# A change to a kernel

A Trainium2 kernel in Tile. Each change is traced through the code before it is run; then its result is given, and at the end why.

## The inputs

From the reference program:

~~~python
D_MODEL = 2048
BATCH = 1
SEQ = 256
DEPTH = 1
CONV_WIDTH = 4
CHUNK = 64
N_BRANCH = 3
BRANCH_WIDTH = D_MODEL // 2
LRU_WIDTH = BRANCH_WIDTH
LRU_BLOCKS = 16
LRU_BLOCK_DIM = LRU_WIDTH // LRU_BLOCKS
LRU_C = 8.0
GLA_HEADS = 4
GLA_DK = D_MODEL // 16
GLA_DV = BRANCH_WIDTH // GLA_HEADS
GLA_LOWRANK = 16
GLA_TAU = 16.0
DN_HEADS = 8
DN_DK = D_MODEL // 16
DN_DV = BRANCH_WIDTH // DN_HEADS
D_FF = 4 * D_MODEL
DEEPNORM_ALPHA = (2.0 * DEPTH) ** 0.25
DEEPNORM_BETA = (8.0 * DEPTH) ** -0.25
LN_EPS = 1e-5
NORM_EPS = 1e-6
IN_SPLITS = (
    LRU_WIDTH,
    LRU_WIDTH,
    GLA_HEADS * GLA_DK,
    GLA_HEADS * GLA_DK,
    GLA_HEADS * GLA_DV,
    GLA_LOWRANK,
    GLA_HEADS * GLA_DV,
    DN_HEADS * (2 * DN_DK + DN_DV),
    DN_HEADS,
    DN_HEADS,
    DN_HEADS * DN_DV,
    N_BRANCH * D_MODEL,
)
D_IN = sum(IN_SPLITS)
kernel_name = 'hybrid_rglru_gla_gdn_deepnorm'
_first_inputs = setup_inputs
_narrow_inputs = setup_inputs
~~~

The reference program's inputs, by name, type and shape:

~~~text
x: float32 [1, 256, 2048]
w_in: float32 [1, 2048, 15392]
lru_conv_w: float32 [1, 4, 1024]
lru_conv_b: float32 [1, 1024]
lru_wa: float32 [1, 16, 64, 64]
lru_ba: float32 [1, 1024]
lru_wi: float32 [1, 16, 64, 64]
lru_bi: float32 [1, 1024]
lru_lambda: float32 [1, 1024]
gla_wa2: float32 [1, 16, 512]
gla_ba2: float32 [1, 512]
gla_norm_g: float32 [1, 256]
dn_conv_w: float32 [1, 4, 3072]
dn_a_log: float32 [1, 8]
dn_dt_bias: float32 [1, 8]
dn_norm_g: float32 [1, 128]
w_branch: float32 [1, 3, 1024, 2048]
b_gate: float32 [1, 3, 2048]
w_out: float32 [1, 2048, 2048]
ln1_g: float32 [1, 2048]
ln1_b: float32 [1, 2048]
mlp_w1: float32 [1, 2048, 8192]
mlp_b1: float32 [1, 8192]
mlp_w2: float32 [1, 8192, 2048]
mlp_b2: float32 [1, 2048]
ln2_g: float32 [1, 2048]
ln2_b: float32 [1, 2048]
~~~

## The kernel

This version passes the check below. Parts that the changes do not touch are left out, as marked.

~~~python
from contextlib import ExitStack
import concourse.bass as bass
import concourse.tile as tile
from concourse import mybir
from concourse._compat import with_exitstack
F32 = mybir.dt.float32
F32R = mybir.dt.float32r
U32 = mybir.dt.uint32
AF = mybir.ActivationFunctionType
ALU = mybir.AluOpType
P = 128
D = 2048
T = 256
KT = D // P
NT = T // P
FF = 4 * D
W = D // 2
ALPHA = 2.0 ** 0.25
LN_EPS = 1e-5
NORM_EPS = 1e-6
GELU_C = 0.7978845608028654
C_LRU_W = 0
C_LRU_B = C_LRU_W + 32
C_LRU_BA = C_LRU_B + 8
C_LRU_BI = C_LRU_BA + 8
C_DN_W = C_LRU_BI + 8
C_BA2 = C_DN_W + 96
C_GLA_G = C_BA2 + 4
C_DN_G = C_GLA_G + 2
# ... lines 30 to 32 left out
C_DTB = C_BB1 + 16
C_SGN = C_DTB + 1
NPAR = C_SGN + 1
K_ID = 0
K_U = 128
K_SL = 256
K_GM = 384
K_M1 = 512
K_M2 = 640
K_ONE = 768
K_SCAN = 896
NCON = K_SCAN + 256
L_LAM = 0
L_ALOG = 8
NLAT = 9
R_ALR = 0
R_B = 32
R_A = 64
@with_exitstack
def trunk_kernel(ctx, tc, xw, xtok, par, lat, con, wab, wa2, wB, wV, wR, wZ, wG, wBr, wO, w1, w2a, w2b, rows, bg, out):
    nc = tc.nc
    ve, sc, te, gp = nc.vector, nc.scalar, nc.tensor, nc.gpsimd
    const = ctx.enter_context(tc.tile_pool(name="const", bufs=1))
    big = ctx.enter_context(tc.tile_pool(name="big", bufs=1))
    wp = ctx.enter_context(tc.tile_pool(name="wp", bufs=3))
    b4 = ctx.enter_context(tc.tile_pool(name="b4", bufs=23))
    sm = ctx.enter_context(tc.tile_pool(name="sm", bufs=3))
    ps = ctx.enter_context(tc.tile_pool(name="ps", bufs=4, space=bass.MemoryType.PSUM))
    dr = ctx.enter_context(tc.tile_pool(name="dr", bufs=2, space=bass.MemoryType.DRAM))
    def mm_tile(name):
        return ps.tile([P, 512], F32, tag="mm", name=name)
    def mx_tile(name):
        return ps.tile([P, 512], F32, tag="mx", name=name)
    def b4_tile(name, shape, dt=F32):
        return b4.tile(shape, dt, tag="b4", name=name)
    def t2_tile(name, shape, dt=F32):
        return sm.tile(shape, dt, tag="t2", name=name, bufs=8)
    def t1_tile(name, shape, dt=F32):
        return sm.tile(shape, dt, tag="t1", name=name, bufs=7)
    def split(raw, hi, lo):
        i1 = sc.copy(hi, raw)
        i2 = ve.tensor_tensor(lo, raw, hi.bitcast(F32), ALU.subtract)
        return i1, i2
    def pairs(name):
        t = [big.tile([P, 8, 2, T], F32R, tag="xx", name=f"{name}{i}", bufs=2) for i in range(2)]
        return t, [v[:, :, 0, :] for v in t], [v[:, :, 1, :] for v in t]
    xx, xh, xl = pairs("xx")
    class Job:
        def __init__(self, src, nk, mm, evac):
            self.src, self.nk, self.mm, self.evac = src, nk, mm, evac
    def load(job):
        job.raw = wp.tile([P, job.nk, P], F32, tag="raw", name="raw")
        nc.sync.dma_start(job.raw, job.src)
    def prep(job, keep=False):
        job.hi, job.lo = [], []
        for a in range(0, job.nk, 8):
            if keep:
                hi, lo = b4_tile("hik", [P, 8, P], F32R), b4_tile("lok", [P, 8, P], F32R)
            else:
                hi = wp.tile([P, 8, P], F32R, tag="hi", name="hi")
                lo = wp.tile([P, 8, P], F32R, tag="lo", name="lo")
            split(job.raw[:, a:a + 8, :], hi, lo)
            job.hi.append(hi)
            job.lo.append(lo)
    def flat(v):
        return v.rearrange("p a t -> p (a t)")
    def mmB(acc, job, r, part, start, stop):
        hi, lo = job.hi[part], job.lo[part]
        for k in range(8):
            te.matmul(acc, lhsT=hi[:, k, :], rhs=flat(r[:, k]), start=start and k == 0, stop=False)
        for k in range(8):
            te.matmul(acc[:, :T], lhsT=lo[:, k, :], rhs=r[:, k, 0, :], start=False, stop=stop and k == 7)
    def both(acc, dst=None):
        s = dst if dst is not None else t1_tile("sum", [P, T])
        sc.copy(s, acc[:, T:])
        ve.tensor_tensor(s, acc[:, :T], s, ALU.add)
        return s
    def jobB(src, evac, r=None):
        r = r or xx
        job = Job(src, 8 * len(r), None, None)
        def mm():
            acc = mm_tile("accB")
            n = len(r)
            for i in range(n):
                mmB(acc, job, r[i], i, i == 0, i == n - 1)
            evac(acc)
        job.mm = mm
        return job
    live = []
    def pump(dve, act):
        for gen in list(live):
            while dve > 0 and act > 0:
                try:
                    c = next(gen)
                except StopIteration:
                    live.remove(gen)
                    break
                if c is None:
                    break
                dve -= c[0]
                act -= c[1]
    def finish():
        while live:
            pump(1e9, 1e9)
# ... lines 137 to 145 left out
    pt = const.tile([P, NPAR], F32, name="pt")
# ... lines 147 to 161 left out
    ct = const.tile([P, NCON], F32, name="ct")
    lt = const.tile([P, NLAT], F32, name="lt")
    wa2_sb = const.tile([16, 512], F32, name="wa2_sb")
    wab_sb = [b4_tile(f"wab{i}", [P, 8, P]) for i in range(2)]
    def load_consts():
        nc.sync.dma_start(ct, con)
        nc.sync.dma_start(lt, lat)
        nc.sync.dma_start(wa2_sb, wa2)
        ve.tensor_copy(SLr, SL)
        ve.tensor_copy(ONEr, ONE)
    def load_wab():
        for i in range(2):
            nc.sync.dma_start(wab_sb[i], wab[:, 8 * i:8 * i + 8, :])
    ident = ct[:, K_ID:K_ID + P]
    U = ct[:, K_U:K_U + P]
    SL = ct[:, K_SL:K_SL + P]
    GM = ct[:, K_GM:K_GM + P].bitcast(U32)
    M1 = ct[:, K_M1:K_M1 + P]
    M2 = ct[:, K_M2:K_M2 + P]
    ONE = ct[:, K_ONE:K_ONE + P]
    SCAN = ct[:, K_SCAN:K_SCAN + 256]
    def col(c):
        return pt[:, c:c + 1]
    SLr = const.tile([P, P], F32R, name="SLr")
    ONEr = const.tile([P, P], F32R, name="ONEr")
    eps = const.tile([P, 4], F32, name="eps")
    gp.memset(eps[:, 0:1], 4 * NORM_EPS)
    gp.memset(eps[:, 1:2], NORM_EPS)
    gp.memset(eps[:, 2:3], 512 * NORM_EPS)
    gp.memset(eps[:, 3:4], LN_EPS)
    g4 = const.tile([P, 3], F32, name="g4")
    ve.tensor_scalar(g4, pt[:, C_GLA_G:C_GLA_G + 3], 0.25, None, ALU.mult)
    zs = const.tile([P, T], F32, name="zs")
    gtok = const.tile([P, NT, 8], F32, name="gtok")
    btok = const.tile([P, NT, 8], F32, name="btok")
    egr0 = const.tile([P, 8], F32, name="egr0")
    egc1 = const.tile([P, 8], F32, name="egc1")
    negc1 = const.tile([P, 8], F32, name="negc1")
    sp8 = const.tile([P, 8], F32, name="sp8")
    gk = []
    def evac_small(acc):
        ve.tensor_scalar(zs, both(acc), col(C_DTB), col(C_SGN), ALU.add, ALU.mult)
        live.append(gen_small())
    def gen_small():
        zg = b4_tile("zg", [P, 4, T])
        ge = b4_tile("ge", [P, 4, T])
        gu = b4_tile("gu", [P, 4, T])
        gr = b4_tile("gr", [P, 4, T])
        yield None
        for hp in range(2):
# ... lines 212 to 216 left out
            for j in range(2):
                h = 2 * hp + j
                ve.tensor_scalar(zg[:, h, :], p[:, j * T:(j + 1) * T], col(C_BA2 + h), None, ALU.add)
        lz = t1_tile("lz", [P, T])
        le = t1_tile("le", [P, T])
        lu = t1_tile("lu", [P, T])
        lr = t1_tile("lr", [P, T])
        lw = sm.tile([P, 5, 8], F32, tag="lw", name="lw", bufs=1)
        ve.tensor_copy(lz, zs)
        ve.tensor_copy(lw[:, 0, :], lt[:, L_LAM:L_LAM + 8])
        sets = [(zg, ge, gu, gr), (lz, le, lu, lr), (lw[:, 0, :], lw[:, 1, :], lw[:, 2, :], lw[:, 3, :])]
        for z, e, u, r in sets:
            ve.scalar_tensor_tensor(e, z, -1.0, z, ALU.mult, ALU.max)
        for z, e, u, r in sets:
            sc.activation(e, e, AF.Exp, scale=-1.0)
        acol = sm.tile([P, 1], F32, tag="acol", name="acol", bufs=1)
        sc.activation(acol, lt[:, L_ALOG:L_ALOG + 1], AF.Exp)
        ve.tensor_copy(lw[:, 4, :], lw[:, 1, :])
        for z, e, u, r in sets:
            ve.tensor_scalar(u, e, 1.0, None, ALU.add)
            ve.scalar_tensor_tensor(e, u, 1.0, e, ALU.subtract, ALU.subtract)
        yield (2, 1)
        for z, e, u, r in sets:
            sc.activation(u, u, AF.Ln)
        for z, e, u, r in sets:
            sc.activation(r, u, AF.Exp, scale=-1.0)
        yield (0, 2)
        for z, e, u, r in sets[::-1]:
            ve.tensor_tensor(e, e, r, ALU.mult)
            ve.tensor_tensor(u, u, e, ALU.subtract)
            if z is not zg and z is not lz:
                ve.tensor_tensor(u, u, lw[:, 4, :], ALU.min)
            ve.scalar_tensor_tensor(z, z, 0.0, u, ALU.min, ALU.subtract)
            yield (1.5, 0)
        ve.tensor_scalar(sp8, lw[:, 0, :], 8.0, None, ALU.mult)
        gk.append(zg)
        wt = lr
        sc.activation(wt, lz, AF.Exp)
        ve.tensor_scalar(wt[R_A:R_A + 32, :], lz[R_A:R_A + 32, :], acol[R_A:R_A + 32, :], None, ALU.mult)
        yield None
        p = mx_tile("p_bg")
        for tt in range(NT):
            te.transpose(p[:, tt * P:(tt + 1) * P], wt[:, tt * P:(tt + 1) * P], ident)
        pv = p[:, :T].rearrange("p (t c) -> p t c", c=P)
        ve.tensor_copy(btok, pv[:, :, R_B:R_B + 8])
        ve.tensor_copy(gtok, pv[:, :, R_A:R_A + 8])
# ... lines 263 to 266 left out
        te.matmul(p2[:, 8:16], lhsT=U, rhs=gtok[:, 1, :], start=True, stop=True)
        sc.activation(egr0, p2[:, 0:8], AF.Exp)
        sc.activation(egc1, p2[:, 8:16], AF.Exp)
        ve.tensor_scalar(negc1, egc1, -1.0, None, ALU.mult)
        yield (1.5, 1.5)
        for h in range(4):
            ve.tensor_tensor_scan(ge[:, h, :], SCAN, zg[:, h, :], 0.0, ALU.mult, ALU.add)
        yield (1.6, 0)
        sc.activation(gu, ge, AF.Exp, scale=1.0 / 16)
        sc.activation(gr, ge, AF.Exp, scale=-1.0 / 16)
        gev = ge.rearrange("p h (c t) -> p (h c) t", t=64)
        zgv = zg.rearrange("p h (c t) -> p (h c) t", t=64)
        ve.tensor_tensor(zgv, gev[:, :, 63:64].to_broadcast([P, 16, 64]), gev, ALU.subtract)
        sc.activation(zg, zg, AF.Exp, scale=1.0 / 16)
        gla["eb"], gla["enb"], gla["ekd"] = gu, gr, zg
        yield (1.2, 3)
    def to_branch(src, hi, lo):
        sc.copy(hi, src)
        ve.tensor_tensor(lo, src, hi.bitcast(F32), ALU.subtract)
    def to_branch_scaled(src, g, hi, lo):
        sc.activation(hi, src, AF.Copy, scale=g)
        ve.scalar_tensor_tensor(lo, src, g, hi.bitcast(F32), ALU.mult, ALU.subtract)
    yh = {}
    yl = {}
    def y_alloc(b):
        yh[b] = [b4_tile(f"yh{b}_{i}", [P, 4, T], F32R) for i in range(2)]
        yl[b] = [b4_tile(f"yl{b}_{i}", [P, 4, T], F32R) for i in range(2)]
    lru = {}
    def conv(acc, dst, c0, bias=None):
        if bias is None:
            sc.activation(dst, acc, AF.Copy, scale=col(c0 + 3))
        else:
            sc.activation(dst, acc, AF.Identity, scale=col(c0 + 3), bias=bias)
        for s in range(1, 4):
            ve.scalar_tensor_tensor(dst[:, s:], acc[:, :T - s], col(c0 + 3 - s), dst[:, s:], ALU.mult, ALU.add)
    def evac_lru_x(k):
        def f(acc):
            if k % 4 == 0:
                lru["xc", k // 4] = b4_tile("xc", [P, 4, T])
            conv(both(acc), lru["xc", k // 4][:, k % 4, :], C_LRU_W + 4 * k, col(C_LRU_B + k))
        return f
    def evac_lru_y(k):
        def f(acc):
            if k % 4 == 0:
                lru["y", k // 4] = b4_tile("yb", [P, 4, T])
            both(acc, lru["y", k // 4][:, k % 4, :])
            if k % 4 == 3:
                live.append(gen_lru(k // 4))
        return f
    def gen_lru(hf):
        xc, yb = lru["xc", hf], lru["y", hf]
        R = b4_tile("lruR", [P, 4, T])
        I = b4_tile("lruI", [P, 4, T])
        A = b4_tile("lruA", [P, 4, T])
        H = b4_tile("lruH", [P, 4, T])
# ... lines 322 to 335 left out
        sc.activation(H, H, AF.Tanh, scale=GELU_C)
# ... lines 337 to 347 left out
        sc.activation(R, R, AF.Sqrt, scale=-1.0)
# ... lines 349 to 362 left out
    def evac_gla_q(h):
        def f(acc):
            if h == 0:
                gla["qe"] = b4_tile("qe", [P, 4, T])
            ve.scalar_tensor_tensor(gla["qe"][:, h, :], both(acc), P ** -0.5, gla["eb"][:, h, :], ALU.mult, ALU.mult)
        return f
    def evac_gla_k(h):
        def f(acc):
            if h == 0:
                gla["ke"] = b4_tile("ke", [P, 4, T])
                gla["kd"] = b4_tile("kd", [P, 4, T])
            acc = both(acc)
            ve.tensor_tensor(gla["ke"][:, h, :], acc, gla["enb"][:, h, :], ALU.mult)
            ve.tensor_tensor(gla["kd"][:, h, :], acc, gla["ekd"][:, h, :], ALU.mult)
        return f
    def silu2(acc, dst, use_act=True):
        t = t1_tile("th", [P, T])
        sc.activation(t, acc, AF.Tanh, scale=0.5)
        ve.scalar_tensor_tensor(dst, t, 1.0, acc, ALU.add, ALU.mult)
    def jobs_tok(src, nkg, rows_of, evac, nm):
        accs = []
        jobs = []
        for kg in range(nkg):
            job = Job(src[kg], 16, None, None)
            def mm(job=job, kg=kg):
                if kg == 0:
                    accs.extend(mm_tile(nm) for _ in range(NT))
                for k4 in range(4):
                    k = 4 * kg + k4
                    hi = job.hi[k4 // 2].rearrange("p k c -> p (k c)")[:, (k4 % 2) * 512:(k4 % 2) * 512 + 512]
                    lo = job.lo[k4 // 2].rearrange("p k c -> p (k c)")[:, (k4 % 2) * 512:(k4 % 2) * 512 + 512]
                    rh, rl = rows_of(k)
                    for tt in range(NT):
                        sh, sl = rh[:, tt * P:(tt + 1) * P], rl[:, tt * P:(tt + 1) * P]
                        te.matmul(accs[tt], lhsT=sh, rhs=hi, start=k == 0, stop=False)
                        te.matmul(accs[tt], lhsT=sl, rhs=hi, start=False, stop=False)
                        te.matmul(accs[tt], lhsT=sh, rhs=lo, start=False, stop=k == 4 * nkg - 1)
                if kg == nkg - 1:
                    for tt in range(NT):
                        evac(tt, accs[tt])
# ... lines 403 to 405 left out
    def x_rows(k):
        return xh[k // 8][:, k % 8, :], xl[k // 8][:, k % 8, :]
    def evac_gla_v(nh):
        def f(tt, acc):
            if nh == 0:
                gla["v", tt] = b4_tile(f"v{tt}", [P, 4, 256])
            (sc.copy if tt else ve.tensor_copy)(
                gla["v", tt].rearrange("p h c -> p (h c)")[:, nh * 512:(nh + 1) * 512], acc)
        return f
    def evac_silu(dic, nm, nh, after=None):
        def f(tt, acc):
            if nh == 0:
                dic[nm, tt] = b4_tile(nm, [P, 1024])
            t = t2_tile("th", [P, 512])
            sc.activation(t, acc, AF.Tanh, scale=0.5)
            ve.scalar_tensor_tensor(dic[nm, tt][:, nh * 512:(nh + 1) * 512], t, 1.0, acc, ALU.add, ALU.mult)
            if nh == 1 and tt == NT - 1 and after:
                live.append(after())
        return f
    def gen_gla():
        yield None
        qe, ke, kd, eb = gla["qe"], gla["ke"], gla["kd"], gla["eb"]
        ss = sm.tile([P, NT, 4], F32, tag="gss", name="gss", bufs=1)
        rs = sm.tile([P, NT, 4], F32, tag="grs", name="grs", bufs=1)
# ... lines 430 to 432 left out
        for tt in range(NT):
# ... lines 434 to 449 left out
        SS = [b4_tile(f"gS{c}", [P, 4, 256]) for c in range(3)]
        for hp in range(2):
            S = {c + 1: SS[c][:, 2 * hp:2 * hp + 2, :] for c in range(3)}
# ... lines 453 to 469 left out
        for hp in range(2):
            S = {c + 1: SS[c][:, 2 * hp:2 * hp + 2, :] for c in range(3)}
# ... lines 472 to 494 left out
        sc.activation(rs, ss, AF.Ln, scale=1.0 / 256, bias=eps[:, 1:2])
        sc.activation(rs, rs, AF.Exp, scale=-0.5)
# ... lines 497 to 515 left out
        def f(acc):
            k = {"q": 0, "k": 8, "v": 16}[kind] + h
            c = t1_tile("cv", [P, T])
            conv(both(acc), c, C_DN_W + 4 * k)
            if kind == "v":
                if h == 0:
                    for tt in range(NT):
                        dn["v"][tt] = b4_tile(f"dv{tt}", [P, 8, P])
                if h % 4 == 0:
                    dn["vc"] = b4_tile("vc", [P, 4, T])
                silu2(c, dn["vc"][:, h % 4, :])
                if h % 4 == 3:
                    live.append(gen_dn_v(h // 4, dn["vc"]))
            else:
                if kind == "k" and h % 2 == 0:
                    dn["qk"][h // 2] = b4_tile(f"qk{h // 2}", [P, 2, 2, T])
                silu2(c, dn["qk"][h // 2][:, h % 2, 0 if kind == "k" else 1, :])
                if kind == "q" and h % 4 == 3:
                    live.append(gen_dn_norm(h // 4))
        return f
    def gen_dn_v(g, vc):
        yield None
        for jp in range(2):
            p = mx_tile("p_v")
            for j in range(2):
                for tt in range(NT):
                    te.transpose(p[:, tt * T + j * P:tt * T + j * P + P], vc[:, 2 * jp + j, tt * P:(tt + 1) * P], ident)
            h = 4 * g + 2 * jp
            for tt in range(NT):
                sc.copy(dn["v"][tt].rearrange("p h c -> p (h c)")[:, h * P:(h + 2) * P], p[:, tt * T:(tt + 1) * T])
            yield (0, 1)
        dn["nv"] = g + 1
# ... lines 548 to 575 left out
    def gen_dn():
        def qkv(h):
            return dn["qk"][h // 2][:, h % 2, :, :]
        ss = sm.tile([P, NT, 8], F32, tag="dss", name="dss", bufs=1)
        rs = sm.tile([P, NT, 8], F32, tag="drs", name="drs", bufs=1)
        o = {}
        quad = lambda p: p.rearrange("p (h c) -> p h c", c=P)
        for tt in range(NT):
            tok = slice(tt * P, (tt + 1) * P)
            M = b4_tile("dM", [P, 8, P])
            PT = b4_tile("dPT", [P, 8, P])
            for g in range(2):
# ... lines 588 to 597 left out
                E = t2_tile("E", [P, 4, P])
                sc.activation(E.rearrange("p h c -> p (h c)"), p, AF.Exp)
                EU = t2_tile("EU", [P, 4, P])
# ... lines 601 to 614 left out
            md = dr.tile([P, 8, 32], F32, tag="md", name="md")
# ... lines 616 to 621 left out
            X = b4_tile("X", [32, 32, 32])
# ... lines 623 to 636 left out
            for src, nm in ((X, "xd"), (mb, "xtd")):
                t = dr.tile([32, 8, 4, 32], F32, tag=nm, name=nm)
# ... lines 639 to 642 left out
            DT = b4_tile("dDT", [P, 8, P])
# ... lines 644 to 699 left out
            if tt == 0:
                kg = b4_tile("kg", [P, 8, P])
# ... lines 702 to 708 left out
                S = b4_tile("dS", [P, 8, P])
# ... lines 710 to 731 left out
            for g in range(2):
# ... lines 733 to 737 left out
                vn[g] = t2_tile("vn", [P, 4, P])
                ve.tensor_tensor(vn[g], quad(p), btok[:, tt, hs].unsqueeze(2).to_broadcast([P, 4, P]), ALU.mult)
                yield (.7, 0)
            yield None
            for g in range(2):
# ... lines 743 to 748 left out
                if tt == 0:
                    sc.copy(ov, p)
                    p = mx_tile("p_S")
                    for j in range(4):
                        te.matmul(p[:, j * P:(j + 1) * P], lhsT=kg[:, 4 * g + j, :], rhs=vn[g][:, j, :],
                                  start=True, stop=True)
                    sc.copy(S[:, hs, :].rearrange("p h c -> p (h c)"), p)
                    yield (0, 1.2)
                else:
                    ve.tensor_tensor(ov, ov, p, ALU.add)
                    yield (.6, 0)
                for j in range(4):
# ... lines 761 to 763 left out
                yield (0, 1.2)
        sc.activation(rs, ss, AF.Ln, scale=1.0 / P, bias=eps[:, 2:3])
        sc.activation(rs, rs, AF.Exp, scale=-0.5)
        y_alloc(2)
        for tt in range(NT):
            ve.tensor_tensor(o[tt], o[tt], rs[:, tt, :].unsqueeze(2).to_broadcast([P, 8, P]), ALU.mult)
            yield (1.1, 0)
            ov = o[tt].rearrange("p h c -> p (h c)")
# ... lines 772 to 783 left out
            yield (1, .9)
    mg = {}
    mh, ml = [], []
    gates = {}
    def load_bg(b, cb):
        t = sm.tile([P, 512], F32, tag="bg", name="bgrow", bufs=1)
        gp.dma_start(t, bg[b:b + 1, cb * 512:(cb + 1) * 512].to_broadcast([P, 512]))
        gates["row"] = t
    def evac_gate(b, cb):
        def f(tt, acc):
            t = t2_tile("gate", [P, 512])
            ve.tensor_tensor(t, acc, gates["row"], ALU.add)
            sc.activation(t, t, AF.Tanh, scale=0.5)
            gates[tt] = t
        return f
    def evac_branch(b, cb):
        def f(tt, acc):
            if b == 0 and cb % 2 == 0:
                mg[tt, cb // 2] = b4_tile(f"mg{tt}", [P, 1024])
            m = mg[tt, cb // 2][:, (cb % 2) * 512:(cb % 2) * 512 + 512]
            t = gates.pop(tt)
            if b == 0:
                ve.scalar_tensor_tensor(m, t, 1.0, acc, ALU.add, ALU.mult)
                return
            ve.scalar_tensor_tensor(t, t, 1.0, acc, ALU.add, ALU.mult)
            gp.tensor_tensor(m, m, t, ALU.add)
            if b == 2 and tt == NT - 1:
                live.append(gen_merged(cb))
        return f
    def gen_merged(cb):
        mh.append(b4_tile(f"mh{cb}", [P, 4, T], F32R))
        ml.append(b4_tile(f"ml{cb}", [P, 4, T], F32R))
        yield None
        for kp in range(2):
            p = mx_tile("p_m")
            for a in range(2):
                c = (cb % 2) * 512 + (2 * kp + a) * P
                for tt in range(NT):
                    te.transpose(p[:, a * T + tt * P:a * T + (tt + 1) * P], mg[tt, cb // 2][:, c:c + P], ident)
            pv = p.rearrange("p (a t) -> p a t", a=2)
            hi, lo = mh[cb][:, 2 * kp:2 * kp + 2, :], ml[cb][:, 2 * kp:2 * kp + 2, :]
            sc.copy(hi, pv)
            ve.tensor_tensor(lo, pv, hi.bitcast(F32), ALU.subtract)
            yield (.7, .7)
    xt = {}
    st = {}
    def jobs_out():
        accs = {}
        jobs = []
        for cb in range(4):
            for kg in range(4):
                job = Job(wO[cb, kg], 16, None, None)
                def mm(job=job, cb=cb, kg=kg):
                    pieces = [(0, 512)] if cb < 3 else [(0, 256), (256, 512)]
                    if kg == 0:
                        for a, b in pieces:
                            for tt in range(NT):
                                accs[cb, a, tt] = mm_tile("accO")
                    def one(k4, a, b, tt):
                        k = 4 * kg + k4
                        o = (k4 % 2) * 512
                        hi = job.hi[k4 // 2].rearrange("p k c -> p (k c)")[:, o + a:o + b]
                        lo = job.lo[k4 // 2].rearrange("p k c -> p (k c)")[:, o + a:o + b]
                        sh = mh[k // 4][:, k % 4, tt * P:(tt + 1) * P]
                        sl = ml[k // 4][:, k % 4, tt * P:(tt + 1) * P]
                        t = accs[cb, a, tt][:, :b - a]
                        te.matmul(t, lhsT=sh, rhs=hi, start=k == 0, stop=False)
                        te.matmul(t, lhsT=sl, rhs=hi, start=False, stop=False)
                        te.matmul(t, lhsT=sh, rhs=lo, start=False, stop=k == KT - 1)
                    def done(a, b, tt):
                        v = xt[tt, cb // 2][:, (cb % 2) * 512 + a:(cb % 2) * 512 + b]
                        ve.scalar_tensor_tensor(v, v, ALPHA, accs[cb, a, tt][:, :b - a], ALU.mult, ALU.add)
                        for c in range(a, b, 256):
                            ve.bn_stats(st[tt][:, 2 * cb + c // 256, :], v[:, c - a:c - a + 256])
                    if kg < 3:
                        for k4 in range(4):
                            for a, b in pieces:
                                for tt in range(NT):
                                    one(k4, a, b, tt)
                    else:
                        for tt in range(NT):
                            for a, b in pieces:
                                for k4 in range(4):
                                    one(k4, a, b, tt)
                                done(a, b, tt)
                job.mm = mm
                jobs.append(job)
        return jobs
    mv_ins = {}
    def norm_stats(tt):
        mv = sm.tile([P, 5], F32, tag="mv", name="mv", bufs=2)
        mv_ins[tt] = ve.bn_aggr(mv[:, 0:2], st[tt].rearrange("p a b -> p (a b)"))
        sc.activation(mv[:, 2:3], mv[:, 1:2], AF.Sqrt, bias=eps[:, 3:4])
        ve.reciprocal(mv[:, 3:4], mv[:, 2:3])
        ve.scalar_tensor_tensor(mv[:, 4:5], mv[:, 0:1], -1.0, mv[:, 3:4], ALU.mult, ALU.mult)
        return mv
# ... lines 880 to 883 left out
    for hf in range(2):
        for k in range(4):
            if 4 * hf + k >= G0 - 1:
                jobs.append(jobB(wB[1 + 4 * hf + k], evac_lru_x(4 * hf + k)))
        for k in range(4):
            jobs.append(jobB(wB[9 + 4 * hf + k], evac_lru_y(4 * hf + k)))
    for h in range(4):
        jobs.append(jobB(wB[17 + h], evac_gla_q(h)))
    for h in range(4):
        jobs.append(jobB(wB[21 + h], evac_gla_k(h)))
    for nh in range(2):
        jobs += jobs_tok(wV[nh], 4, x_rows, evac_gla_v(nh), "accV")
    for nh in range(2):
        jobs += jobs_tok(wR[nh], 4, x_rows, evac_silu(gla, "r", nh, gen_gla), "accR")
    for h in range(8):
        jobs.append(jobB(wB[25 + 8 + h], evac_dn("k", h)))
        jobs.append(jobB(wB[25 + h], evac_dn("q", h)))
    for h in range(8):
        jobs.append(jobB(wB[25 + 16 + h], evac_dn("v", h)))
    def y_rows(b):
        return lambda k: (yh[b][k // 4][:, k % 4, :], yl[b][k // 4][:, k % 4, :])
    hooks = {}
    for b in range(3):
        for cb in range(4):
            hooks[len(jobs)] = lambda b=b, cb=cb: load_bg(b, cb)
            jobs += jobs_tok(wG[b, cb], 4, x_rows, evac_gate(b, cb), "accG")
            if (b, cb) == (2, 0):
                hooks[len(jobs)] = finish
            jobs += jobs_tok(wBr[b, cb], 2, y_rows(b), evac_branch(b, cb), "accY")
        if b == 0:
            for nh in range(2):
                jobs += jobs_tok(wZ[nh], 4, x_rows, evac_silu(dn, "dz", nh), "accZ")
    n_mix = len(jobs)
    jobs += jobs_out()
    def run_jobs(js, hooks=()):
        for i, job in enumerate(js):
            for nxt in js[i:i + 2]:
                if not hasattr(nxt, "raw"):
                    load(nxt)
                    getattr(nxt, "prep", lambda: prep(nxt))()
            if i in hooks:
                hooks[i]()
            job.mm()
            if job.nk == 16:
                pump(2.0, 2.2)
            else:
                pump(0.6, 1.0)
    def before_out():
        dummy = sm.tile([P, 1], F32, tag="dummy", name="dummy", bufs=1)
        sc.activation(dummy, gates["row"][:, 0:1], AF.Sqrt, scale=0.0, bias=eps[:, 3:4])
        for tt in range(NT):
            st[tt] = sm.tile([P, 8, 6], F32, tag="bn", name="bn", bufs=2)
            for i in range(2):
                xt[tt, i] = b4_tile(f"xt{tt}{i}", [P, 1024])
                nc.sync.dma_start(xt[tt, i], xtok[tt * P:(tt + 1) * P, i * 1024:(i + 1) * 1024])
    xx1, x1h, x1l = pairs("xx1")
    h = []
    def evac_h(c):
        def f(acc):
            if c % 4 == 0:
                h.append(b4_tile(f"h{c // 4}", [P, 4, T]))
            t = t1_tile("hr", [P, T])
            sc.activation(t, acc[:, T:], AF.Identity, bias=col(C_B1 + c))
            ve.tensor_tensor(t, acc[:, :T], t, ALU.add)
            ve.scalar_tensor_tensor(h[c // 4][:, c % 4, :], t, 0.0, t, ALU.max, ALU.mult)
        return f
    G = 3
    js = [jobB(w1[c], evac_h(c), xx1) for c in range(FF // P)]
    def prep_first():
        live.append(gen_first())
    def gen_first():
        for a, job in enumerate(js[:G]):
            load(job)
            job.hk, job.lk = [], []
            for i in range(2):
                n, mk = (4, t2_tile) if (a, i) == (0, 0) else (8, b4_tile)
                for c in range(8 * i, 8 * i + 8, n):
                    hi, lo = mk("hi1", [P, n, P], F32R), mk("lo1", [P, n, P], F32R)
                    split(job.raw[:, c:c + n, :], hi, lo)
                    job.hk += [hi[:, k, :] for k in range(n)]
                    job.lk += [lo[:, k, :] for k in range(n)]
                    yield (.15 * n, .12 * n)
# ... lines 966 to 970 left out
    for q in range(4):
        for tt in range(NT):
# ... lines 973 to 977 left out
        for kp in range(2):
            p = mx_tile("p_x1")
            for a in range(2):
                k = 4 * q + 2 * kp + a
                for tt in range(NT):
                    te.transpose(p[:, a * T + tt * P:a * T + (tt + 1) * P],
                                 xt[tt, q // 2][:, (k % 8) * P:(k % 8 + 1) * P], ident)
            for a in range(2):
                k = 4 * q + 2 * kp + a
                t = t1_tile("x1t", [P, T])
                if k % 4 == 3:
                    sc.activation(t, p[:, a * T:(a + 1) * T], AF.Identity, scale=col(C_G1 + k), bias=col(C_BB1 + k))
                else:
                    ve.tensor_scalar(t, p[:, a * T:(a + 1) * T], col(C_G1 + k), col(C_BB1 + k), ALU.mult, ALU.add)
                i_act, i_dve = split(t, x1h[k // 8][:, k % 8, :], x1l[k // 8][:, k % 8, :])
            for a in range(2):
                k = 4 * q + 2 * kp + a
                for m in range(G):
                    hi, lo = js[m].hk[k], js[m].lk[k]
                    te.matmul(acc[m], lhsT=hi, rhs=flat(xx1[k // 8][:, k % 8]), start=k == 0, stop=False)
                    te.matmul(acc[m][:, :T], lhsT=lo, rhs=x1h[k // 8][:, k % 8, :], start=False, stop=k == KT - 1)
        if q == 1:
            load(js[G])
            with tc.issue_after(i_act.ins), tc.issue_after(i_dve.ins):
                prep(js[G])
    for a in range(G):
        evac_h(a)(acc[a])
    rb = {}
    def row(i, nm):
        t = []
        for j in range(2):
            r = b4_tile(f"{nm}{j}", [P, 1024])
            nc.gpsimd.dma_start(r, rows[i:i + 1, j * 1024:(j + 1) * 1024].to_broadcast([P, 1024]))
            t.append(r)
        return t
    def gen_res():
        g, b = row(0, "r_g1"), row(1, "r_b1")
        for tt in range(NT):
            for i in range(2):
                ve.tensor_tensor(xt[tt, i], xt[tt, i], g[i], ALU.mult)
                yield (1.1, 0)
                ve.tensor_tensor(xt[tt, i], xt[tt, i], b[i], ALU.add)
                yield (1.1, 0)
        b2 = row(2, "r_b2")
        for tt in range(NT):
            for i in range(2):
                ve.scalar_tensor_tensor(xt[tt, i], xt[tt, i], ALPHA, b2[i], ALU.mult, ALU.add)
                yield (1.1, 0)
    live.append(gen_res())
    NK2 = FF // P
    def prep_m2(job, kper):
        prep(job, job.keep)
        job.h = {}
        n, mk = (4, b4_tile) if job.keep else (2, t2_tile)
        for k in range(job.k0, job.k0 + kper, n):
            hh, hl = mk("hh", [P, n, T], F32R), mk("hl", [P, n, T], F32R)
            split(h[k // 4][:, k % 4:k % 4 + n, :], hh, hl)
            for a in range(n):
                job.h[k + a] = hh[:, a, :], hl[:, a, :]
    NDEF = 2
    late = []
    def finals(tt, m):
        for i in range(2):
            for c in range(2):
                cs = slice(c * 512, (c + 1) * 512)
                v = xt[tt, i][:, cs]
                eng = nc.sync
                if i == 0 and c < tt:
                    sc.activation(v, v, AF.Identity, scale=m[:, 3:4], bias=m[:, 4:5])
                    gp.tensor_tensor(v, v, rb["g"][i][:, cs], ALU.mult)
                    gp.tensor_tensor(v, v, rb["b"][i][:, cs], ALU.add)
                    eng = nc.scalar
                else:
                    with ExitStack() as behind:
                        if (tt, i, c) == (0, 1, 1):
                            behind.enter_context(tc.issue_after(mv_ins[1].ins))
                        ve.scalar_tensor_tensor(v, v, m[:, 0:1], rb["g"][i][:, cs], ALU.subtract, ALU.mult)
                        ve.scalar_tensor_tensor(v, v, m[:, 3:4], rb["b"][i][:, cs], ALU.mult, ALU.add)
                eng.dma_start(out[tt * P:(tt + 1) * P, i * 1024 + c * 512:i * 1024 + (c + 1) * 512], v)
    def jobs_m2(src, c0, ncol, pieces, mk):
        kper = 2048 // ncol
        accs = {}
        jobs = []
        def done(a, b, tt):
            v = xt[tt, c0 // 1024][:, c0 % 1024 + a:c0 % 1024 + b]
            ve.tensor_tensor(v, accs[a, tt][:, :b - a], v, ALU.add)
            for c in range(c0 + a, c0 + b, 256):
                ve.bn_stats(st[tt][:, c // 256, :], xt[tt, c0 // 1024][:, c % 1024:c % 1024 + 256])
        def gen_done():
            for a, b in pieces:
                for tt in range(NT):
                    done(a, b, tt)
                    yield (1.3, 0)
        for kg in range(NK2 // kper):
            job = Job(src[kg], 16, None, None)
            job.k0 = kg * kper
            job.keep = c0 + ncol == D and kg >= NK2 // kper - NDEF
            job.prep = lambda job=job: prep_m2(job, kper)
            def mm(job=job, kg=kg):
                if kg == 0:
                    for a, b in pieces:
                        for tt in range(NT):
                            accs[a, tt] = mk("accM")
                def one(kk, a, b, tt):
                    k = job.k0 + kk
                    o = kk * ncol
                    hi = job.hi[o // 1024].rearrange("p k c -> p (k c)")[:, o % 1024 + a:o % 1024 + b]
                    lo = job.lo[o // 1024].rearrange("p k c -> p (k c)")[:, o % 1024 + a:o % 1024 + b]
                    sh, sl = [t[:, tt * P:(tt + 1) * P] for t in job.h[k]]
                    t = accs[a, tt][:, :b - a]
                    te.matmul(t, lhsT=sh, rhs=hi, start=k == 0, stop=False)
                    te.matmul(t, lhsT=sl, rhs=hi, start=False, stop=False)
                    te.matmul(t, lhsT=sh, rhs=lo, start=False, stop=k == NK2 - 1)
                last = kg == NK2 // kper - 1
                if c0 + ncol == D and kg >= NK2 // kper - NDEF:
                    for a, b in pieces:
                        for kk in range(kper):
                            one(kk, a, b, 0)
                    late.append(one)
                    if last:
                        for a, b in pieces:
                            done(a, b, 0)
                        m0 = norm_stats(0)
                        for a, b in pieces:
                            for f in late:
                                for kk in range(kper):
                                    f(kk, a, b, 1)
                            done(a, b, 1)
                        m1 = norm_stats(1)
                        finals(0, m0)
                        finals(1, m1)
                    return
                for kk in range(kper):
                    for a, b in pieces:
                        for tt in range(NT):
                            one(kk, a, b, tt)
                if last:
                    live.append(gen_done())
            job.mm = mm
            jobs.append(job)
        return jobs
    def new_stats():
        for tt in range(NT):
            st[tt] = sm.tile([P, 8, 6], F32, tag="bn", name="bn", bufs=2)
    j2 = jobs_m2(w2a, 0, 1024, [(0, 512), (512, 1024)], mx_tile)
    j2 += jobs_m2(w2b[0], 1024, 512, [(0, 512)], mm_tile)
    j2 += jobs_m2(w2b[1], 1536, 512, [(0, 256), (256, 512)], mx_tile)
    n1 = len(js) - G
    run_jobs(js[G:] + j2, {n1 - 1: finish, n1: new_stats,
                           n1 + len(j2) - 9: lambda: rb.update(g=row(3, "r_g2"), b=row(4, "r_bb2"))})
def lay_out(inputs):
    import numpy as np
    f = {k: np.asarray(v) for k, v in inputs.items()}
    f = {k: v[0] for k, v in f.items()}
    z = np.zeros
    def tiles(w):
        k, n = w.shape
        return np.ascontiguousarray(w.reshape(k // P, P, n // P, P).transpose(2, 1, 0, 3))
    def blocks(w, nk, nc_):
        k, n = w.shape
        return np.ascontiguousarray(
            w.reshape(k // P // nk, nk, P, n // nc_, nc_).transpose(3, 0, 2, 1, 4)
        ).reshape(n // nc_, k // P // nk, P, 16, P)
# ... lines 1141 to 1148 left out
    small[:, R_A:R_A + 8] = da
    wB = np.concatenate([tiles(t) for t in (small, lx, ly, gq, gk, qkv)], 0)
    wG = np.stack([blocks(gl[:, b * D:(b + 1) * D], 4, 512) for b in range(3)], 0)
    wBr = np.stack([blocks(f["w_branch"][b], 4, 512) for b in range(3)], 0)
    def ch(v):
        return v.reshape(-1, P).T
    def cw(v):
        return v.reshape(4, -1, P).transpose(2, 1, 0).reshape(P, -1)
    par = z((P, NPAR), np.float32)
    def put(c, v):
        par[:, c:c + v.shape[1]] = v
    put(C_LRU_W, cw(f["lru_conv_w"]))
    put(C_LRU_B, ch(f["lru_conv_b"]))
# ... lines 1162 to 1169 left out
    put(C_BB1, ch(f["ln1_b"]))
    par[R_A:R_A + 8, C_DTB] = f["dn_dt_bias"]
    lat = z((P, NLAT), np.float32)
    lat[:, L_LAM:L_LAM + 8] = ch(f["lru_lambda"])
    lat[R_A:R_A + 8, L_ALOG] = f["dn_a_log"]
    par[:, C_SGN] = 1.0
    par[R_A:R_A + 32, C_SGN] = -1.0
    con = z((P, NCON), np.float32)
    i = np.arange(P)
    r, c = i[:, None], i[None, :]
    con[:, K_ID:K_ID + P] = r == c
    con[:, K_U:K_U + P] = r <= c
    con[:, K_SL:K_SL + P] = r > c
    con[:, K_GM:K_GM + P] = (r <= c) & (r // 64 == c // 64)
    con[:, K_M1:K_M1 + P] = (r // 32 % 2 == 1) & (c // 32 == r // 32 - 1)
    con[:, K_M2:K_M2 + P] = (r >= 64) & (c < 64)
    con[:, K_ONE:K_ONE + P] = 1.0
    con[:, K_SCAN:K_SCAN + 256] = (np.arange(256) % 64 != 0)[None, :]
    wab = z((P, 16, P), np.float32)
    for s, nm in ((0, "lru_wa"), (8, "lru_wi")):
        for b in range(16):
            o = 64 * (b % 2)
            wab[o:o + 64, s + b // 2, o:o + 64] = f[nm][b]
    rows = np.stack([f["ln1_g"], f["ln1_b"], f["mlp_b2"], f["ln2_g"], f["ln2_b"]], 0)
    return dict(
        xw=np.ascontiguousarray(np.concatenate(
            [x.T.reshape(KT, P, T).transpose(1, 0, 2)] + [wB[t] for t in range(4)], 2)),
        xtok=np.ascontiguousarray(x), par=par, lat=lat, con=con, wab=wab,
        wa2=np.ascontiguousarray(f["gla_wa2"]), wB=wB, wV=blocks(gv, 4, 512), wR=blocks(gr, 4, 512), wZ=blocks(dz, 4, 512),
        wG=wG, wBr=wBr, bg=np.ascontiguousarray(f["b_gate"]),
        wO=blocks(f["w_out"], 4, 512), w1=tiles(f["mlp_w1"]), w2a=blocks(f["mlp_w2"][:, :1024], 2, 1024)[0],
        w2b=blocks(f["mlp_w2"][:, 1024:], 4, 512), rows=rows)
def kernel(**inputs):
    import concourse.bacc as _bacc
    from concourse.bass_utils import run_bass_kernel_spmd as _run
    nc = _bacc.Bacc("TRN2", target_bir_lowering=False, num_devices=1)
    arrays, args = {}, {}
    for name, a in lay_out(inputs).items():
        arrays[f"in_{name}_dram"] = a
        args[name] = nc.dram_tensor(f"in_{name}_dram", a.shape, mybir.dt.from_np(a.dtype), kind="ExternalInput").ap()
    args["out"] = nc.dram_tensor("out_0_dram", (T, D), F32, kind="ExternalOutput").ap()
    with tile.TileContext(nc) as tc:
        trunk_kernel(tc, **args)
    r = _run(nc, [arrays], core_ids=[0])
    return r.results[0]["out_0_dram"].reshape(1, T, D)
~~~

## The check

Each version is built for the chip and then run in the instruction-level simulator with its race detector on. The run must end, and the outputs must be finite and agree with the reference within bounds. A version can fail by a data race, a semaphore race, a deadlock, NaN or inf, wrong values, a read of memory that it has not written, or a refusal by the build. The simulator fills memory that was never written with NaN and refuses most reads of bytes that still belong to an earlier tile. Tile gives a tile its slot at its first write; tiles of one tag take their slots in the order in which the code first writes them, while other ready work may be reordered; a deadlock over slots is found when the kernel is built. The race detector takes semaphore waits and drains, with what follows from them, as order. Queue order serves between TensorE's matmuls and transposes, except in the row-tile case below; on another engine it does not order a compute instruction's write after an earlier compute instruction's read, whatever the distance. It also counts as data races, when nothing orders them, two engines on one PSUM bank and 32-partition quadrant, reads included; two matmuls from different row tiles of one tiling mode into one bank and quadrant; and two Pool instructions in which different Q7 cores both read or both write the same 16 partitions, the cores being counted from each operand's start partition. A wait on an engine's compute instruction covers its earlier compute instructions. Most reads of SBUF or PSUM bytes last written under another tensor's name are refused, padding included.

## Change 1, to the kernel above

~~~diff
--- before.py
+++ after.py
@@ -49,7 +49,7 @@
 R_B = 32
 R_A = 64
 @with_exitstack
-def trunk_kernel(ctx, tc, xw, xtok, par, lat, con, wab, wa2, wB, wV, wR, wZ, wG, wBr, wO, w1, w2a, w2b, rows, bg, out):
+def trunk_kernel(ctx, tc, xw, xtok, par, lat, con, wab, wa2, wB, wV, wR, wZ, wG, wBr, wO, w1, w2, rows, bg, out):
     nc = tc.nc
     ve, sc, te, gp = nc.vector, nc.scalar, nc.tensor, nc.gpsimd
     const = ctx.enter_context(tc.tile_pool(name="const", bufs=1))
@@ -236,11 +236,15 @@
             ve.tensor_scalar(u, e, 1.0, None, ALU.add)
             ve.scalar_tensor_tensor(e, u, 1.0, e, ALU.subtract, ALU.subtract)
         yield (2, 1)
+        ln = sc.activation(gu, gu, AF.Ln)
+        for z, e, u, r in sets[1:]:
+            with tc.issue_after(ln.ins):
+                ln = sc.activation(u, u, AF.Ln)
         for z, e, u, r in sets:
-            sc.activation(u, u, AF.Ln)
-        for z, e, u, r in sets:
-            sc.activation(r, u, AF.Exp, scale=-1.0)
+            with tc.issue_after(ln.ins):
+                sc.activation(r, u, AF.Exp, scale=-1.0)
         yield (0, 2)
+        yield None
         for z, e, u, r in sets[::-1]:
             ve.tensor_tensor(e, e, r, ALU.mult)
             ve.tensor_tensor(u, u, e, ALU.subtract)
@@ -253,6 +257,7 @@
         wt = lr
         sc.activation(wt, lz, AF.Exp)
         ve.tensor_scalar(wt[R_A:R_A + 32, :], lz[R_A:R_A + 32, :], acol[R_A:R_A + 32, :], None, ALU.mult)
+        yield None
         yield None
         p = mx_tile("p_bg")
         for tt in range(NT):
@@ -787,7 +792,7 @@
     gates = {}
     def load_bg(b, cb):
         t = sm.tile([P, 512], F32, tag="bg", name="bgrow", bufs=1)
-        gp.dma_start(t, bg[b:b + 1, cb * 512:(cb + 1) * 512].to_broadcast([P, 512]))
+        nc.sync.dma_start(t, bg[b:b + 1, cb * 512:(cb + 1) * 512].to_broadcast([P, 512]))
         gates["row"] = t
     def evac_gate(b, cb):
         def f(tt, acc):
@@ -834,11 +839,9 @@
             for kg in range(4):
                 job = Job(wO[cb, kg], 16, None, None)
                 def mm(job=job, cb=cb, kg=kg):
-                    pieces = [(0, 512)] if cb < 3 else [(0, 256), (256, 512)]
                     if kg == 0:
-                        for a, b in pieces:
-                            for tt in range(NT):
-                                accs[cb, a, tt] = mm_tile("accO")
+                        for tt in range(NT):
+                            accs[cb, tt] = mm_tile("accO")
                     def one(k4, a, b, tt):
                         k = 4 * kg + k4
                         o = (k4 % 2) * 512
@@ -846,23 +849,22 @@
                         lo = job.lo[k4 // 2].rearrange("p k c -> p (k c)")[:, o + a:o + b]
                         sh = mh[k // 4][:, k % 4, tt * P:(tt + 1) * P]
                         sl = ml[k // 4][:, k % 4, tt * P:(tt + 1) * P]
-                        t = accs[cb, a, tt][:, :b - a]
+                        t = accs[cb, tt][:, a:b]
                         te.matmul(t, lhsT=sh, rhs=hi, start=k == 0, stop=False)
                         te.matmul(t, lhsT=sl, rhs=hi, start=False, stop=False)
-                        te.matmul(t, lhsT=sh, rhs=lo, start=False, stop=k == KT - 1)
+                        te.matmul(t, lhsT=sh, rhs=lo, start=False, stop=k == KT - 1 and b == 512)
                     def done(a, b, tt):
                         v = xt[tt, cb // 2][:, (cb % 2) * 512 + a:(cb % 2) * 512 + b]
-                        ve.scalar_tensor_tensor(v, v, ALPHA, accs[cb, a, tt][:, :b - a], ALU.mult, ALU.add)
+                        ve.scalar_tensor_tensor(v, v, ALPHA, accs[cb, tt][:, a:b], ALU.mult, ALU.add)
                         for c in range(a, b, 256):
                             ve.bn_stats(st[tt][:, 2 * cb + c // 256, :], v[:, c - a:c - a + 256])
                     if kg < 3:
                         for k4 in range(4):
-                            for a, b in pieces:
-                                for tt in range(NT):
-                                    one(k4, a, b, tt)
+                            for tt in range(NT):
+                                one(k4, 0, 512, tt)
                     else:
                         for tt in range(NT):
-                            for a, b in pieces:
+                            for a, b in [(0, 512)]:
                                 for k4 in range(4):
                                     one(k4, a, b, tt)
                                 done(a, b, tt)
@@ -1025,89 +1027,80 @@
                 yield (1.1, 0)
     live.append(gen_res())
     NK2 = FF // P
-    def prep_m2(job, kper):
+    KPER = 2
+    def prep_m2(job):
         prep(job, job.keep)
         job.h = {}
-        n, mk = (4, b4_tile) if job.keep else (2, t2_tile)
-        for k in range(job.k0, job.k0 + kper, n):
-            hh, hl = mk("hh", [P, n, T], F32R), mk("hl", [P, n, T], F32R)
-            split(h[k // 4][:, k % 4:k % 4 + n, :], hh, hl)
-            for a in range(n):
-                job.h[k + a] = hh[:, a, :], hl[:, a, :]
-    NDEF = 2
+        hh, hl = t2_tile("hh", [P, KPER, T], F32R), t2_tile("hl", [P, KPER, T], F32R)
+        split(h[job.k0 // 4][:, job.k0 % 4:job.k0 % 4 + KPER, :], hh, hl)
+        for a in range(KPER):
+            job.h[job.k0 + a] = hh[:, a, :], hl[:, a, :]
+    NDEF = 3
     late = []
     def finals(tt, m):
         for i in range(2):
             for c in range(2):
                 cs = slice(c * 512, (c + 1) * 512)
                 v = xt[tt, i][:, cs]
-                eng = nc.sync
-                if i == 0 and c < tt:
-                    sc.activation(v, v, AF.Identity, scale=m[:, 3:4], bias=m[:, 4:5])
-                    gp.tensor_tensor(v, v, rb["g"][i][:, cs], ALU.mult)
-                    gp.tensor_tensor(v, v, rb["b"][i][:, cs], ALU.add)
-                    eng = nc.scalar
-                else:
-                    with ExitStack() as behind:
-                        if (tt, i, c) == (0, 1, 1):
-                            behind.enter_context(tc.issue_after(mv_ins[1].ins))
-                        ve.scalar_tensor_tensor(v, v, m[:, 0:1], rb["g"][i][:, cs], ALU.subtract, ALU.mult)
-                        ve.scalar_tensor_tensor(v, v, m[:, 3:4], rb["b"][i][:, cs], ALU.mult, ALU.add)
-                eng.dma_start(out[tt * P:(tt + 1) * P, i * 1024 + c * 512:i * 1024 + (c + 1) * 512], v)
-    def jobs_m2(src, c0, ncol, pieces, mk):
-        kper = 2048 // ncol
+                with ExitStack() as behind:
+                    if (tt, i, c) == (0, 1, 1):
+                        behind.enter_context(tc.issue_after(mv_ins[1].ins))
+                    ve.scalar_tensor_tensor(v, v, m[:, 0:1], rb["g"][i][:, cs], ALU.subtract, ALU.mult)
+                    ve.scalar_tensor_tensor(v, v, m[:, 3:4], rb["b"][i][:, cs], ALU.mult, ALU.add)
+                nc.sync.dma_start(out[tt * P:(tt + 1) * P, i * 1024 + c * 512:i * 1024 + (c + 1) * 512], v)
+    def jobs_m2(src, half, mk):
         accs = {}
         jobs = []
+        pieces = [(0, 512), (512, 1024)]
         def done(a, b, tt):
-            v = xt[tt, c0 // 1024][:, c0 % 1024 + a:c0 % 1024 + b]
-            ve.tensor_tensor(v, accs[a, tt][:, :b - a], v, ALU.add)
-            for c in range(c0 + a, c0 + b, 256):
-                ve.bn_stats(st[tt][:, c // 256, :], xt[tt, c0 // 1024][:, c % 1024:c % 1024 + 256])
+            v = xt[tt, half][:, a:b]
+            ve.tensor_tensor(v, accs[a // 512, tt][:, a % 512:a % 512 + b - a], v, ALU.add)
+            for c in range(a, b, 256):
+                ve.bn_stats(st[tt][:, 4 * half + c // 256, :], xt[tt, half][:, c:c + 256])
         def gen_done():
             for a, b in pieces:
                 for tt in range(NT):
                     done(a, b, tt)
-                    yield (1.3, 0)
-        for kg in range(NK2 // kper):
+                    yield (1.6, 0)
+        for kg in range(NK2 // KPER):
             job = Job(src[kg], 16, None, None)
-            job.k0 = kg * kper
-            job.keep = c0 + ncol == D and kg >= NK2 // kper - NDEF
-            job.prep = lambda job=job: prep_m2(job, kper)
+            job.k0 = kg * KPER
+            job.keep = half == 1 and kg >= NK2 // KPER - NDEF
+            job.prep = lambda job=job: prep_m2(job)
             def mm(job=job, kg=kg):
                 if kg == 0:
                     for a, b in pieces:
                         for tt in range(NT):
-                            accs[a, tt] = mk("accM")
+                            accs[a // 512, tt] = mk("accM")
                 def one(kk, a, b, tt):
                     k = job.k0 + kk
-                    o = kk * ncol
-                    hi = job.hi[o // 1024].rearrange("p k c -> p (k c)")[:, o % 1024 + a:o % 1024 + b]
-                    lo = job.lo[o // 1024].rearrange("p k c -> p (k c)")[:, o % 1024 + a:o % 1024 + b]
+                    hi = job.hi[kk].rearrange("p k c -> p (k c)")[:, a:b]
+                    lo = job.lo[kk].rearrange("p k c -> p (k c)")[:, a:b]
                     sh, sl = [t[:, tt * P:(tt + 1) * P] for t in job.h[k]]
-                    t = accs[a, tt][:, :b - a]
+                    t = accs[a // 512, tt][:, a % 512:a % 512 + b - a]
                     te.matmul(t, lhsT=sh, rhs=hi, start=k == 0, stop=False)
                     te.matmul(t, lhsT=sl, rhs=hi, start=False, stop=False)
-                    te.matmul(t, lhsT=sh, rhs=lo, start=False, stop=k == NK2 - 1)
-                last = kg == NK2 // kper - 1
-                if c0 + ncol == D and kg >= NK2 // kper - NDEF:
+                    te.matmul(t, lhsT=sh, rhs=lo, start=False, stop=k == NK2 - 1 and b % 512 == 0)
+                last = kg == NK2 // KPER - 1
+                if job.keep:
                     for a, b in pieces:
-                        for kk in range(kper):
+                        for kk in range(KPER):
                             one(kk, a, b, 0)
+                        if last:
+                            done(a, b, 0)
                     late.append(one)
                     if last:
-                        for a, b in pieces:
-                            done(a, b, 0)
                         m0 = norm_stats(0)
                         for a, b in pieces:
                             for f in late:
-                                for kk in range(kper):
+                                for kk in range(KPER):
                                     f(kk, a, b, 1)
                             done(a, b, 1)
                         m1 = norm_stats(1)
                         finals(0, m0)
                         finals(1, m1)
                     return
-                for kk in range(kper):
+                for kk in range(KPER):
                     for a, b in pieces:
                         for tt in range(NT):
                             one(kk, a, b, tt)
@@ -1119,9 +1112,7 @@
     def new_stats():
         for tt in range(NT):
             st[tt] = sm.tile([P, 8, 6], F32, tag="bn", name="bn", bufs=2)
-    j2 = jobs_m2(w2a, 0, 1024, [(0, 512), (512, 1024)], mx_tile)
-    j2 += jobs_m2(w2b[0], 1024, 512, [(0, 512)], mm_tile)
-    j2 += jobs_m2(w2b[1], 1536, 512, [(0, 256), (256, 512)], mx_tile)
+    j2 = jobs_m2(w2[0], 0, mx_tile) + jobs_m2(w2[1], 1, mm_tile)
     n1 = len(js) - G
     run_jobs(js[G:] + j2, {n1 - 1: finish, n1: new_stats,
                            n1 + len(j2) - 9: lambda: rb.update(g=row(3, "r_g2"), b=row(4, "r_bb2"))})
@@ -1197,8 +1188,7 @@
         xtok=np.ascontiguousarray(x), par=par, lat=lat, con=con, wab=wab,
         wa2=np.ascontiguousarray(f["gla_wa2"]), wB=wB, wV=blocks(gv, 4, 512), wR=blocks(gr, 4, 512), wZ=blocks(dz, 4, 512),
         wG=wG, wBr=wBr, bg=np.ascontiguousarray(f["b_gate"]),
-        wO=blocks(f["w_out"], 4, 512), w1=tiles(f["mlp_w1"]), w2a=blocks(f["mlp_w2"][:, :1024], 2, 1024)[0],
-        w2b=blocks(f["mlp_w2"][:, 1024:], 4, 512), rows=rows)
+        wO=blocks(f["w_out"], 4, 512), w1=tiles(f["mlp_w1"]), w2=blocks(f["mlp_w2"], 2, 1024), rows=rows)
 def kernel(**inputs):
     import concourse.bacc as _bacc
     from concourse.bass_utils import run_bass_kernel_spmd as _run
~~~

### Trace

1. Hunks in order.
 - The signature has `w2` for `w2a, w2b`.
 - `gen_small`: the Ln and Exp activations are chained with `tc.issue_after`, and two `yield None` are added. Touched: `gu`, `gr` (tag b4), `lu`, `lr` (tag t1), `lw`, and pump timing.
 - `load_bg`: the DMA moves from gp to `nc.sync` (tag bg, bufs=1).
 - `jobs_out`: `accs[cb, tt]`, one bank each (tag mm).
 - `prep_m2`, `NDEF = 3`, `finals`, `jobs_m2`: two halves of 1024 columns with `KPER = 2`; tags b4, t2, mm, mx.
 - `lay_out`: `w2=blocks(f["mlp_w2"], 2, 1024)`.

2. Signature and layout. `kernel` passes `**args` by the names from `lay_out`, so `w2` matches. `mlp_w2` is [8192, 2048], so `blocks` gives (2, 32, 128, 2, 1024), reshaped to [2, 32, 128, 16, 128]. `w2[half][kg]` is [128, 16, 128], the shape of `raw`. Columns 0 to 1023 of a raw row are K-tile 2kg and the next 1024 are 2kg+1. `prep` cuts at 8·128 = 1024, so `job.hi[kk]` is exactly K-tile `k0 + kk`. Closed.

3. Chain in `gen_small`. The first Ln acts on `gu`, which is `sets[0][2]`, and `sets[1:]` covers `lu` and `lw[:, 2, :]`; no Ln is lost or doubled. Each `issue_after` adds an ACT-to-ACT edge from an earlier instruction to a later one. The Exps wait for the last Ln, which needs only DVE work traced before `yield (2, 1)`. No edge points backwards, so there is no cycle.

4. Do the extra yields make a consumer run before its producer is traced? Jobs before `evac_gla_q(0)`: xw carries four wB tiles, which suggests G0 = 4 (the line is left out). Then come lx3, ly0-3, lx4-7 and ly4-7, 13 jobs with nk = 16, each followed by `pump(2.0, 2.2)`.
 - If no pump came earlier: pump 1 takes the first None. Pump 2 yields (2, 1) and dve reaches 0.
 - Pump 3 yields (0, 2), leaving act .2, then stops at the new None.
 - Pump 4 takes 1.5 twice. Pump 5 takes the third 1.5, writes `sp8`, and reaches a None.
 - Pump 6 takes the second new None. Pump 7 takes one more None, pump 8 another, and pump 9 takes (1.5, 1.5) and (1.6, 0). Pump 10 sets `gla["eb"]`.
 
 `evac_gla_q` runs in job 14, so `eb` exists with three pumps to spare.

5. `sp8` is probably read in `gen_lru`, whose lines are partly left out. `gen_lru(0)` is appended in job 5 (ly3) and first advanced in pump 5. `gen_small` is earlier in `live`, so `sp8` is written before `gen_lru` gets its turn in that pump. Part of the `hp` loop is left out; its printed remainder has no yield. Closed on the printed lines.

6. Slots held longer. Of the t1 tiles, `lz`, `le` and `lu` finish by pump 5; only `wt = lr` lasts until the transposes in pump 7, leaving six of 7 for `both`. In b4, all four of `zg, ge, gu, gr` are first written by pump 3, as before. `ge` lives until about pump 9; `gen_lru(1)` starts only after job 13. A rough count (wab 2, these 4, lru tiles 6 for half 0, xc1, the y tiles 4) stays under 23. The p_bg tile is allocated and consumed in one step, so mx order is sound.

7. `load_bg` on sync. Can the queue block itself? The bgrow write waits for the `evac_gate` readers of the previous (b, cb). Those need gate matmuls whose raw loads were traced earlier on sync. Hook i runs after the loads of jobs i and i+1, and none of the previous readers needs a load behind the bgrow DMA. Operands: F32 to F32, SBUF destination, a source broadcast. The Trainium skill's DMA page says a source may repeat and reserves for GpSimd only casts, accumulates and irregular work, so HWDGE may carry it.

8. `jobs_out`. For each cb, two [128, 512] tiles in separate banks, with four mm slots. `one(k4, 0, 512, tt)` starts at k = 0 (kg 0, k4 0) and stops at k = 15, b = 512. At kg = 3 tt 0 finishes, `done(0, 512, 0)` reads its bank while TensorE writes the tt 1 bank; the banks differ. `bn_stats` writes indices 2cb and 2cb+1, over four cb all eight. cb 2 reuses the slots of cb 0 after its `done`, earlier in code.

9. `jobs_m2` accumulation. Keys are `a // 512` in {0, 1} and tt in {0, 1}: four tiles, mx for half 0, mm for half 1, each tag with four banks. Slice `a % 512` is 0, width 512. First trip kg 0: k = 0 starts each bank. Middle trip kg 15: k = 30, 31, `h[7][:, 2:4]`. Last trip kg 31: k = 62, 63; stop holds since b is 512 or 1024. One group per bank, so no start clears another's bits, which is the accumulation hazard of the skill's PSUM page.

10. Deferral. Kept jobs are kg 29, 30 and 31 of half 1. tt 0 runs at once and `late` collects three closures, each bound to its job by the default argument. At kg 31, tt 1 replays k = 58..63 for piece 0, `done`, then piece 1. tt 1 had k = 0..57 from the ordinary path, so all 64 K-tiles are added once. For tt 0, `done(a, b, 0)` runs after each piece's last matmul.

11. Slots of the kept operands. t2 holds hh/hl of jobs 29 to 31 = 6; when 29 is prepared, job 28 holds 2 more: at most 8 even without release, of 8. b4: hik/lok are 4 per job = 12; `xt` 4; `rb` g and b 4, loaded at index n1+55 (half 1, kg 23); h tiles left at prep 29 (k0 = 58) are h[14] and h[15]: 2. The sum is 22 of 23. At n1+55, h[12..15] + xt 4 + rb 4 = 12. `gen_res` rows were released by the `finish` hook at n1−1. Closed.

12. The hi/lo tags (bufs 3): prep(i+1) runs before mm(i), and its second hi needs hi[0] of job i released by TensorE. mm(i) needs only prep(i), including its hh split, all traced before prep(i+1). ACT waiting there cannot hold up mm(i). The order kk 0 then kk 1 frees hi[0] first.

13. Statistics. Half 0's `gen_done` yields 1.6 four times, two per pump, done early in half 1. Indices 0..3 come from half 0 and 4..7 from half 1, on the st of `new_stats` at n1. `norm_stats(0)` sees all eight written.

14. `finals`: (v − mean)·g, then ·rstd + b, on DVE with column scalars `m[:, 0:1]` and `m[:, 3:4]`; `mv_ins[1]` is set by `norm_stats(1)` before. The output DMA follows its own writers by Tile's dependencies. The removed ACT/Pool path leaves no waiter.

15. Weighing: no fault was found. The riskiest new access is the kept b4/t2 operands read late, closed by `job.keep = half == 1 and kg >= NK2 // KPER - NDEF` with 22 of 23 and 8 of 8 slots. What remains is the pump timing in partly omitted generators. The forecast is that the version passes.

Verdict before the run: it passes the check (chance of passing: 88 in 100).

### Result

The version passed the check. It also gave the right result on a Trainium2 chip.

## Why change 1 passed

A near version deadlocked:

~~~text
DeadlockException: Deadlock detected!
Tile hik_13520 (needed by I-13522, InstTensorCopy from kernel.py::73) is waiting for a slot of tag 'b4' of pool 'b4' (bufs=23); all of that tag's slots are held by h15_10990, hh_13460, hh_13498, hik_13452, hik_13456, hik_13490, hik_13494, hik_13516, hl_13461, hl_13499, lok_13453, lok_13457, lok_13491, lok_13495, lok_13517, r_bb20_13270, r_bb21_13272, r_g20_13266, r_g21_13268, xt00_7360, xt01_7362, xt10_7365, xt11_7367.
If the tiles on a line above must be live at the same time, raise bufs= for their tag or give some of them another tag.
  line 1202, in kernel: with tile.TileContext(nc) as tc:
~~~

From that version to this one:

~~~diff
--- before.py
+++ after.py
@@ -853,5 +853,5 @@
                         te.matmul(t, lhsT=sh, rhs=hi, start=k == 0, stop=False)
                         te.matmul(t, lhsT=sl, rhs=hi, start=False, stop=False)
-                        te.matmul(t, lhsT=sh, rhs=lo, start=False, stop=k == KT - 1)
+                        te.matmul(t, lhsT=sh, rhs=lo, start=False, stop=k == KT - 1 and b == 512)
                     def done(a, b, tt):
                         v = xt[tt, cb // 2][:, (cb % 2) * 512 + a:(cb % 2) * 512 + b]
@@ -865,5 +865,5 @@
                     else:
                         for tt in range(NT):
-                            for a, b in [(0, 256), (256, 512)] if (cb, tt) == (3, 1) else [(0, 512)]:
+                            for a, b in [(0, 512)]:
                                 for k4 in range(4):
                                     one(k4, a, b, tt)
@@ -1032,6 +1032,5 @@
         prep(job, job.keep)
         job.h = {}
-        mk = b4_tile if job.keep else t2_tile
-        hh, hl = mk("hh", [P, KPER, T], F32R), mk("hl", [P, KPER, T], F32R)
+        hh, hl = t2_tile("hh", [P, KPER, T], F32R), t2_tile("hl", [P, KPER, T], F32R)
         split(h[job.k0 // 4][:, job.k0 % 4:job.k0 % 4 + KPER, :], hh, hl)
         for a in range(KPER):
@@ -1082,5 +1081,5 @@
                     te.matmul(t, lhsT=sh, rhs=hi, start=k == 0, stop=False)
                     te.matmul(t, lhsT=sl, rhs=hi, start=False, stop=False)
-                    te.matmul(t, lhsT=sh, rhs=lo, start=False, stop=k == NK2 - 1)
+                    te.matmul(t, lhsT=sh, rhs=lo, start=False, stop=k == NK2 - 1 and b % 512 == 0)
                 last = kg == NK2 // KPER - 1
                 if job.keep:
@@ -1093,5 +1092,5 @@
                     if last:
                         m0 = norm_stats(0)
-                        for a, b in [(0, 512), (512, 768), (768, 1024)]:
+                        for a, b in pieces:
                             for f in late:
                                 for kk in range(KPER):
~~~

The riskiest place is tag `b4` (`bufs=23`) while `NDEF = 3` keeps kg 29, 30 and 31 for the replay `for f in late`. Their `hik`/`lok` are read until kg 31's `mm`, so none is freed earlier: 3 × 4 = 12 slots. With four `xt` tiles, four `r_g2`/`r_bb2` rows and the last `h` tile, the need is 21. What keeps it there is `hh, hl = t2_tile("hh", [P, KPER, T], F32R), t2_tile("hl", [P, KPER, T], F32R)`: the six activation splits sit in `t2`, whose eight slots hold them beside job 28's two.

In the near version `mk = b4_tile if job.keep else t2_tile` put those six in `b4`: 27 needed of 23. The message shows it. The holders are five `hik`, five `lok`, two `hh`, two `hl`, four rows, four `xt` and `h15`, 23 in all. `hik_13520`, very likely kg 31's second half, waits for slots that only kg 31's own later work would free: its `hh`/`hl` split for `h15`, its replay for the kept tiles, and `finals` for the rows and `xt`.

The deciding rule is in the message: tiles of one tag that must be live together need that many slots. Before the change, `NDEF = 2` protected it: 8 `hik`/`lok`, 4 `hh`/`hl`, 8 rows and `xt`, one `h`, 21.

The trace in hindsight. The forecast was right. Step 11 decided it: it placed `hh`/`hl` in `t2` and summed `b4` below 23.

Step 11: "The sum is 22 of 23" should be 21. `h[14]` is last read by kg 29's `split`, before kg 31's tiles; the message holds only `h15`. Step 6: "`ge` lives until about pump 9" should be pump 10, by step 4's own count.

Steps 4 and 5 rested partly on left-out lines (`G0`, the `hp` loop, `gen_lru`), and step 6's b4 count was rough. The pass settles pump timing and slot order for this build; the correct chip run covers the result there.

To carry over. When a change defers more jobs for a later replay, count every tile the replay still reads, per tag, at the last deferred job's prep, together with the long-lived tiles of that tag, against `bufs`.
